# A change to a kernel

A Trainium2 kernel in raw Bass. Each change is traced through the code before it is run; then its result is given, and at the end why.

## The inputs

From the reference program:

~~~python
D_MODEL = 1024
BATCH = 1
SEQ = 512
DEPTH = 2
EPS = 1e-6
HEAD_DIM = 64
Q_BLOCK = 128
LRU_WIDTH = 512
LRU_BLOCKS = 8
LRU_BLOCK = LRU_WIDTH // LRU_BLOCKS
CONV_WIDTH = 4
LRU_C = 8.0
NSA_HEADS = 8
NSA_KV_GROUPS = 2
NSA_HPG = NSA_HEADS // NSA_KV_GROUPS
CMP_LEN = 32
CMP_STRIDE = 16
CMP_HIDDEN = 128
SLC_LEN = 64
SLC_TOPN = 8
WIN = 512
FORCE_SCORE = 1e4
DSA_HEADS = 16
DSA_KV_HEADS = 2
DSA_HPG = DSA_HEADS // DSA_KV_HEADS
IDX_HEADS = 8
IDX_DIM = 64
IDX_TOPK_MAX = 256
D_FF = -(-8 * D_MODEL // (3 * 256)) * 256
NSA_Q = NSA_HEADS * HEAD_DIM
NSA_KV = NSA_KV_GROUPS * HEAD_DIM
IN0_SIZES = (LRU_WIDTH, LRU_WIDTH, NSA_Q, NSA_KV, NSA_KV, NSA_KV, NSA_KV, NSA_KV, NSA_KV, NSA_HEADS * 3)
IN0 = sum(IN0_SIZES)
MIX0 = LRU_WIDTH + NSA_Q
IN1_SIZES = (DSA_HEADS * HEAD_DIM, DSA_KV_HEADS * HEAD_DIM, DSA_KV_HEADS * HEAD_DIM, IDX_HEADS * IDX_DIM, IDX_DIM, IDX_HEADS)
IN1 = sum(IN1_SIZES)
MIX1 = DSA_HEADS * HEAD_DIM
A_WIDTH = D_MODEL // 2
CHUNK = 128
BLOCK = 128
def setup_inputs(seed=0):
    out = dict(first_inputs(seed))
    for name, value in second_inputs(seed + 1).items():
        if name != "x":
            out[name + "_2"] = value
    return out
def setup_inputs(seed=0):
    import zlib
    import numpy as np
    out = dict(_drawn_inputs(seed))
    spreads = {}
    factors = {'l0_norm_mix': 3.32,
     'l0_norm_ffn': 2.95,
     'l0_mod_b': 2.993,
     'l0_conv_b': 4.936,
     'l0_lru_ba': 8.0,
     'l0_lru_bx': 8.0,
     'l0_cmp_pe_k': 7.447,
     'l0_cmp_w1_k': 2.783,
     'l0_cmp_w2_k': 2.684,
     'l1_norm_mix': 3.877,
     'l1_norm_ffn': 2.92,
     'l1_mod_b': 4.042,
     'even_norm_g_2': 3.423,
     'even_b_in_2': 3.221,
     'even_v_ln_g_2': 8.0,
     'even_v_ln_b_2': 8.0,
     'even_b_s_2': 6.364,
     'even_conv_b_2': 3.26,
     'even_conv_ln_g_2': 16.002,
     'even_conv_ln_b_2': 16.433,
     'odd_norm_g_2': 8.0,
     'ffn_norm_g_2': 3.054,
     'ffn_conv_b_2': 3.133,
     'final_norm_g_2': 8.092}
    for name, (base, spread) in spreads.items():
        noise = np.random.default_rng([zlib.crc32(name.encode()), seed]).standard_normal(out[name].shape)
        drawn = base * np.exp(spread * noise) if base else spread * noise
        out[name] = jnp.asarray(drawn.astype(out[name].dtype))
    for name, factor in factors.items():
        out[name] = (out[name] * factor).astype(out[name].dtype)
    return out
~~~

## The kernel

This version passes the check below. Parts that the changes do not touch are left out, as marked.

~~~python
from contextlib import ExitStack
import numpy as np
import concourse.bass as bass
from concourse import mybir
F32 = mybir.dt.float32
F32R = mybir.dt.float32r
ALU = mybir.AluOpType
ACT = mybir.ActivationFunctionType
AX_X = mybir.AxisListType.X
P = 128
D = 1024
T = 512
KB = D // P
QB = T // P
HD = 64
SCALE = HD ** -0.5
EPS = 1e-6
NEG = -1e30
TAKEN = -3e38
FF = 2816
FC = FF // P
PARTS = (8, 8, 6)
LRU = 512
LC = LRU // P
CMP_LEN, CMP_STRIDE, NCMP = 32, 16, (T - 32) // 16 + 1
TOPK = 128
IDX_HEADS = 8
TAPS_LRU, TAPS_CONV, TAPS_FFN = 4, 31, 3
RING = 4
LRU_C = 8.0
IDX_SCALE = HD ** -0.5
HIGHEST = 3e38
AHEAD = 2
FFN_PANELS = 2 * FC + KB * len(PARTS)
P_KC, P_VC = 0, 1
P_AX = 2
P_Q0 = P_AX + LC
P_AGATE = P_Q0 + 4
P_KS, P_KW, P_VS, P_VW = range(P_AGATE + LC, P_AGATE + LC + 4)
# ... lines 40 to 50 stand in the diff
P_U = P_V2 + 4
P_OUT2 = P_U + 4
P_TAP = P_AG + 4
TAPS_WITH = {P_TAP + _n: taps for _n, taps in enumerate((2, 2, 2, 2, 2, 4, 2, 4, 4, 2))}
POOL_TAPS = sum(TAPS_WITH.values())
PE_TAPS = 18
DONE_ORDER = (0, 3, 2, 1)
P_FFN2 = P_OUT2 + KB
P_Q3 = P_FFN2 + FFN_PANELS
P_K3 = P_Q3 + KB
P_V3 = P_K3 + KB
P_OUT3 = P_V3 + KB
P_FFN3 = P_OUT3 + KB
N_PANELS = P_FFN3 + FFN_PANELS
assert all(p % 2 == 0 for p in (P_VS, P_V1, P_V2, P_V3))
MOD = 6 * KB
BATCHES = KB // 2
MOD_FIRST = 4 * BATCHES
PAIRS = (2 * MOD - MOD_FIRST) // 2
MOD_UNTIL = P_FFN0 + 2 * (2 * 8 + KB)
def block_freed(m, w):
    return BATCHES + 2 * m + w - 1
PAIR_AT = {}
for _p in range(MOD_UNTIL):
    if _p % 2 and _p != P_OUT0 + 1 or _p in (8, P_AGATE, 14, 16):
        PAIR_AT[_p] = len(PAIR_AT)
assert len(PAIR_AT) == PAIRS and P_FFN0 % 2 == 0
# ... lines 78 to 92 left out
def build(nc, A):
    with ExitStack() as ctx:
        base = (nc.sbuf_base + 63) // 64 * 64
        place = [base]
        def sb(name, shape, dt=F32, at=None):
            size = int(np.prod(shape[1:])) * 4
# ... lines 99 to 104 left out
        bank = [ctx.enter_context(nc.psum_tensor(f"bank{n}", [P, 512], F32)) for n in range(8)]
# ... lines 106 to 109 left out
        h_hi = sb("h_hi", [P, KB, T], F32R)
        h_lo = sb("h_lo", [P, KB, T], F32R)
# ... lines 112 to 190 left out
        q1 = g("q1", [P, KB, T], 0)
        qi = g("qi", [P, 4, T], 16)
        kiT = g("kiT", [P, T], 24)
        k1 = sb("k1", [P, T], at=mx)
# ... lines 195 to 239 left out
        bank_free = sem("bank_free")
# ... lines 241 to 264 left out
        score_ready = sem("score_ready")
# ... lines 266 to 306 left out
        relu_ready = sem("relu_ready")
        idx_added = sem("idx_added")
        idx_pool_added = sem("idx_pool_added")
# ... lines 310 to 352 left out
        first, second = (h_hi, h_lo), (g_hi, g_lo)
# ... lines 354 to 380 left out
        def q_of(run, pair, b):
            i, c, _ = pair
            return (q0, q1, q3)[run][rows_of(b), c, P * i:P * i + P]
        def k_of(run, pair, b):
# ... lines 385 to 388 left out
            return k1[rows_of(b), 0:n] if run == 1 else k3[rows_of(b), c, 0:n]
# ... lines 390 to 401 left out
        INDEX = [(i, c) for i in reversed(range(1, QB)) for c in range(IDX_HEADS // 2)]
        FIRST_INDEX = IDX_HEADS // 2
        GROUP = (4, 2, 2)
        GROUPS = [N_PAIR // size for size in GROUP]
        OT_AT = [sum(GROUPS[:run]) for run in range(3)]
        FIRST_OUT = (4, 0, 0)
        def group_of(run, n):
            return n // GROUP[run]
        def group_ended(run, n):
            return n >= 0 and n % GROUP[run] == GROUP[run] - 1
        def blocks_of(run, n, of):
            i = PAIRS1[n][0]
            both = sorted(TURNS[0] if i in TURNS[0] else TURNS[1])
            assert both[0] == min(PAIRS0[n][0], PAIRS0[n ^ 1][0])
            return of[:, both[0]:both[1] + 1:both[1] - both[0], :]
        def place_in_group(run, n):
            i = (PAIRS0, PAIRS1, PAIRS1)[run][n][0]
            return P * (1 if i >= QB // 2 else 0)
        def group_bank(run, n):
            return bank[4 + group_of(run, n) % 2]
        def row_of(n, b, w):
            return prob[:, PROB_SLOT[n % PROB_STEPS], b, 0:w]
        def out_block(run, n, of):
            k = FIRST_OUT[run] + (PAIRS0, PAIRS1, PAIRS1)[run][n][1]
            return blocks_of(run, n, of[:, k, :].rearrange("p (i t) -> p i t", i=QB))
        def out_landed(run, k):
# ... lines 428 to 434 stand in the diff
            fixed = max(EARLY[run], 1)
            return bank[4 + b] if n < fixed else bank[own[(2 * (n - fixed) + b) % len(own)]]
        @block.sync
        def _(sp_):
            def load_raw(p, slot=None, after=None):
                if after is not None:
                    sp_.wait_ge(lo_ready, after)
                sp_.dma_start(raw[:, p % RING if slot is None else slot, :], A["panels"][p])\
                    .then_inc(raw_landed[p % RING if slot is None else slot], 16)
            def load_block(w, b, after=None):
                if after is not None:
                    sp_.wait_ge(mod_summed, after)
                sp_.dma_start(modraw[:, w, :], A["blocks"][b]).then_inc(mod_landed[w], 16)
            def load_first(n):
                sp_.dma_start(first_mods[n][:, :, :], A["first"][n]).then_inc(first_landed[n], 16)
            sp_.dma_start(cols[:, :], A["cols"]).then_inc(consts_landed, 16)
            sp_.dma_start(x[:, :, :], A["x"]).then_inc(x_landed, 16)
            load_first(0)
            for p in range(3):
                load_raw(p)
            for n in range(1, BATCHES):
                load_first(n)
            load_raw(3)
            for w in range(2):
                load_block(w, w)
            for p in range(P_FFN0):
# ... lines 461 to 481 left out
        def _(pool):
# ... lines 483 to 505 left out
            def recurrence_low(c):
                pool.wait_ge(y_hi, c + 1)
                of = (2, 3, 0, 1)[c]
                pool.tensor_tensor(h_lo[:, of, :], ya[:, of, :], h_hi[:, of, :].bitcast(F32), ALU.subtract).then_inc(y_lo, 1)
# ... lines 510 to 516 left out
            split_from(P_OUT0 + RING, P_Q1 - P_OUT0)
            for p in range(P_Q1, P_OUT1):
                split_lo(p + RING, (p + RING) % RING)
                for n in (2 * (p - P_Q1), 2 * (p - P_Q1) + 1):
                    if n < 2 * len(INDEX) - IDX_HEADS:
                        i, hh = INDEX[(n + IDX_HEADS) // 2][0], n % IDX_HEADS
# ... lines 523 to 528 left out
            split_from(P_OUT1 + RING, P_AG - P_OUT1 - RING)
# ... lines 530 to 546 left out
        def _(pe):
# ... lines 548 to 562 left out
            def by_k(p, m_hi, m_lo, ready, ks):
                for k in ks:
                    pe.wait_ge(h_lo_ready, ready + k + 1)
                    for slot in range(p % RING, p % RING + 3):
                        if k == 0:
                            pe.wait_ge(lo_ready, p + slot - p % RING + 1)
                            if p >= RING:
                                pe.wait_ge(bank_free, p + slot - p % RING - RING + 1)
# ... lines 571 to 575 left out
            def panel(p, slot, m_hi, m_lo, nk=KB, moving=None):
                pe.wait_ge(lo_ready, p + 1)
                if not isinstance(p, int) or p >= RING:
                    pe.wait_ge(bank_free, p - RING + 1)
                for k in range(nk):
                    if moving is not None:
                        pe.wait_ge(moving[0], moving[1] + k + 1)
                    wh, wl = w_hi[:, slot, P * k:P * k + P], w_lo[:, slot, P * k:P * k + P]
                    m = three(bank[slot][:, :], wh, wl, m_hi[:, k, :], m_lo[:, k, :], k == 0, k == nk - 1)
                m.then_inc(panel_done, 1)
            def token_panels(p, beside=None):
                pe.wait_ge(lo_ready, p + 2)
                pe.wait_ge(bank_free, p - RING + 2)
                slot = p % RING
                m_hi, m_lo = second if p >= P_V3 else first
                for j in range(QB):
                    out = bank[slot + j // 2][:, 2 * P * (j % 2):2 * P * (j % 2) + 2 * P]
                    for k in range(KB):
                        wh, wl = w_hi[:, slot:slot + 2, P * k:P * k + P], w_lo[:, slot:slot + 2, P * k:P * k + P]
                        th, tl = m_hi[:, k, P * j:P * j + P], m_lo[:, k, P * j:P * j + P]
                        m = three(out, th, tl, wh, wl, k == 0, k == KB - 1)
                    if j == QB - 1:
                        m.then_inc(panel_done, 2)
                    if beside is not None:
                        beside(j)
            def panels(p0, n, m_hi, m_lo, nk=KB, moving=None):
                with pe.Fori(0, n // 4) as it:
                    for j in range(4):
                        panel(it * 4 + (p0 + j), (p0 + j) % RING, m_hi, m_lo, nk, moving if j == 0 else None)
                for p in range(p0 + n // 4 * 4, p0 + n):
                    panel(p, p % RING, m_hi, m_lo, nk)
            def two_first(p, m_hi, m_lo, size, f):
                for ks in (range(size - 1), range(size - 1, size)):
                    for q in (p, p + 1):
                        at = q % RING
                        if ks[0] == 0:
                            pe.wait_ge(lo_ready, q + 1)
                            pe.wait_ge(bank_free, q - RING + 1)
# ... lines 614 to 646 left out
            def ffn(layer, p0, r):
                f, p = FC * layer, p0
                up, down = UP_FROM[layer], DOWN_FROM[layer]
                for n, size in enumerate(PARTS):
                    begun = 0
                    if n == 0 and r in FOLDED:
                        panel(p, p % RING, *up, moving=(h_lo_ready, KB * H_OF[r]))
                        column_sums(r)
                        panel(p + 1, (p + 1) % RING, *up)
                        spread(r, bank[5], QB)
                        begun = 2
                    elif n == 0:
                        by_k(p, *up, KB * H_OF[r], range(KB))
                        panel(p + 3, (p + 3) % RING, *up)
                        begun = 4
                    panels(p + begun, 2 * size - begun, *up)
                    p += 2 * size
                    if layer == 1 and n == len(PARTS) - 1:
                        panels(p, KB, *down, size, moving=(f_lo_ready, f))
                    else:
                        two_first(p, *down, size, f)
                        panels(p + 2, KB - 2, *down, size)
                    p += KB
                    f += size
            def attention(run, p_out, last_panels=None):
                pairs_, at = (PAIRS0, PAIRS1, PAIRS1)[run], N_PAIR * run
                def scores(n):
# ... lines 674 to 679 stand in the diff
                        pe.wait_ge(masked_ready, 2 * (at + n) + 2 - len(SCORE_BANKS[run]))
                    w = P * (pairs_[n][0] + 1)
                    for b in range(2):
                        pe.matmul(score_bank(run, n, b)[:, 0:w], q_of(run, pairs_[n], b), k_of(run, pairs_[n], b),
                                  start=True, stop=True).then_inc(score_ready, 1)
                def turn(n):
                    pe.wait_ge(weights_ready, at + n + 1)
                    for b, copied in enumerate((pt_even, pt_odd)):
                        if n:
                            pe.wait_ge(copied, at + n)
                        for j in range(pairs_[n][0] + 1):
                            m = pe.transpose(bank[2 + b][:, P * j:P * j + P],
                                             prob[:, PROB_SLOT[n % PROB_STEPS], b, P * j:P * j + P], ident[:, :])
                        m.then_inc(pt_done, 1)
                def values(n):
                    g, out, at_col = group_of(run, n), group_bank(run, n), place_in_group(run, n)
                    if n % GROUP[run] == 0 and g >= 2:
                        pe.wait_ge(ot_lo, OT_AT[run] + g - 1)
                    i, c, br = pairs_[n]
                    if run == 0 and n % GROUP[run] == 0:
                        for b in range(2):
                            pe.matmul(out[rows_of(b), 0:2 * P].rearrange("p (i t) -> p i t", i=2),
                                      vdiag[:, 2 * (c % 2) + b, :], blocks_of(run, n, cpT[:, c // 2, :, :]),
                                      start=True, stop=False)
                    pe.wait_ge(pt_even, at + n + 1)
                    pe.wait_ge(pt_odd, at + n + 1)
# ... lines 706 to 711 left out
                def out_part(p, ks):
                    slot, (m_hi, m_lo) = p % RING, OUT_IN[run]
                    if ks[0] == 0:
                        pe.wait_ge(lo_ready, p + 1)
                        pe.wait_ge(bank_free, p - RING + 1)
# ... lines 717 to 736 left out
                for p in (p_out, p_out + 1):
                    out_part(p, range(KB - 1))
                for p in (p_out, p_out + 1):
# ... lines 740 to 751 left out
            by_k(0, h_hi, h_lo, 0, (0, 1, 2, 3))
            first_batch(2)
            first_batch(3)
            by_k(0, h_hi, h_lo, 0, (4, 5, 6, 7))
# ... lines 756 to 770 left out
            def gate_products():
                pe.wait_ge(gate_split, 2)
                for k in range(KB):
                    m = three(bank[5][0:24, :], wg_hi[:, k, :], wg_lo[:, k, :], h_hi[:, k, :], h_lo[:, k, :],
# ... lines 775 to 803 left out
            for p in range(3, P_VS):
                panel(p, p % RING, h_hi, h_lo)
# ... lines 806 to 820 left out
                    pe.wait_ge(lsig_ready, 4)
                    hidden_and_gates_turned()
                elif p == 9:
                    pe.wait_ge(hid_copied, 1)
                    second_layer()
                elif p == 10:
                    pe.wait_ge(cmp_ready, 1)
                    pe.wait_ge(bank_free, P_AGATE)
                    compressed_scores()
                elif p == 11:
                    pe.wait_ge(cs_added, 1)
                    lru_gates(2)
                elif p == 12:
                    pe.wait_ge(lsig_ready, 6)
                    lru_gates(3)
                elif p == 14:
                    pe.wait_ge(lsig_ready, 8)
                    pe.wait_ge(cscaled, 1)
                    compressed_turned()
            def last_panels(beside):
                token_panels(P_VS, beside)
                pe.wait_ge(bank_free, P_OUT0)
            attention(0, P_OUT0, last_panels)
            for p in range(P_OUT0 + 2, P_OUT0 + KB):
                panel(p, p % RING, h_hi, h_lo)
            rstd(1)
            ffn(0, P_FFN0, 1)
# ... lines 848 to 856 stand in the diff
                    pe.wait_ge(relu_ready, 2 * m - 2)
                for b in range(2):
# ... lines 859 to 871 stand in the diff
            ffn(1, P_FFN1, 3)
            for k_range in (range(KB - 1), range(KB - 1, KB)):
                for p in (P_AG, P_AG + 1):
                    slot = p % RING
                    if k_range[0] == 0:
                        pe.wait_ge(lo_ready, p + 1)
                        pe.wait_ge(bank_free, p - RING + 1)
                    for k in k_range:
                        pe.wait_ge(h_lo_ready, KB * H_OF[5] + k + 1)
                        m = three(bank[slot][:, :], w_hi[:, slot, P * k:P * k + P], w_lo[:, slot, P * k:P * k + P],
                                  h_hi[:, k, :], h_lo[:, k, :], k == 0, k == KB - 1)
                    if k_range[0]:
                        m.then_inc(panel_done, 1)
            column_sums_twice()
            def k_blocks(p, ks, ready):
                slot = p % RING
                if ks[0] == 0:
                    pe.wait_ge(lo_ready, p + 1)
                    pe.wait_ge(bank_free, p - RING + 1)
                for k in ks:
                    if ready:
                        pe.wait_ge(y_lo, LC + k + 1)
                    m = three(bank[slot][:, :], w_hi[:, slot, P * k:P * k + P], w_lo[:, slot, P * k:P * k + P],
                              h_hi[:, k, :], h_lo[:, k, :], k == 0, k == KB - 1)
                    if k == KB - 1:
                        m.then_inc(panel_done, 1)
            k_blocks(P_AG + 2, range(4), False)
# ... lines 899 to 901 left out
            panels(P_AG + 3, 5, h_hi, h_lo)
            def taps_of_chunk3(ks):
                pe.wait_ge(diag_ready, 1)
                pe.wait_ge(rb4_ready, 1)
                pe.wait_ge(bank_free, P_V2)
# ... lines 907 to 917 left out
            token_panels(P_V2)
            taps_of_chunk3(range(9))
            token_panels(P_V2 + 2)
            taps_of_chunk3(range(9, PE_TAPS))
            for p in range(P_U, P_OUT2):
                panel(p, p % RING, h_hi, h_lo)
# ... lines 924 to 926 left out
            for c in range(4):
                pe.wait_ge(bank_free, P_U + c + 1)
# ... lines 929 to 957 left out
            panels(P_OUT2 + 4, KB - 4, h_hi, h_lo)
            ffn(2, P_FFN2, 7)
            for p in range(P_Q3, P_V3):
                panel(p, p % RING, g_hi, g_lo, moving=(h_lo_ready, KB * H_OF[8]) if p == P_Q3 else None)
# ... lines 962 to 965 left out
            token_panels(P_V3)
            for p in range(P_V3 + 2, P_OUT3 - 2, 2):
                token_panels(p)
            def last_panels(beside):
                token_panels(P_OUT3 - 2, beside)
                pe.wait_ge(bank_free, P_OUT3)
# ... lines 972 to 977 left out
        def _(act):
            def split_hi(p, slot=None, landed=None):
                if isinstance(p, int):
                    if p >= N_PANELS:
                        return
                    slot, landed = p % RING, 16 * (p // RING + 1)
                act.wait_ge(raw_landed[slot], landed)
                if not isinstance(p, int) or p >= RING:
                    act.wait_ge(panel_done, p - RING + 1)
                act.activation(w_hi[:, slot, :], raw[:, slot, :], ACT.Copy).then_inc(hi_ready, 1)
            def split_hi_loop(it, p):
                split_hi(it * 4 + p, p % RING, it * 16 + 16 * (p // RING + 1))
# ... lines 990 to 1001 left out
            def h_high(r):
                for k in range(KB):
                    if r == 0 and k == 4:
                        split_hi(3)
                    act.wait_ge(t_ready, KB * H_OF[r] + k + 1)
                    act.activation(h_hi[:, k, :], tn[:, k % 2, :], ACT.Identity, bias=shift(r, k)).then_inc(h_hi_ready, 1)
            def project(p0, r):
                for n in range(KB):
                    if n < KB - 1:
                        split_hi(p0 + n + RING)
                    act.wait_ge(bank_free, p0 + n + 1)
                    square(r, n, x[:, n, :])
                split_hi(p0 + KB - 1 + RING)
            def project_folded(p0, r):
                for n in range(KB):
                    act.wait_ge(bank_free, p0 + n + 1)
                    act.activation(FOLD_IN[r][0][:, n, :], x[:, n, :], ACT.Copy, scale=gain(r, n)).then_inc(h_hi_ready, 1)
# ... lines 1019 to 1023 left out
                    split_hi(p0 + n + RING)
            def ffn(layer, p0, r):
                f, p = FC * layer, p0
                for part, size in enumerate(PARTS):
                    with act.Fori(0, size // 2) as it:
                        for a in range(2):
# ... lines 1030 to 1039 left out
                            act.activation(DOWN_FROM[layer][0][:, it * 2 + a, :], prod[:, a, :], ACT.Copy).then_inc(f_hi_ready, 1)
# ... lines 1041 to 1060 left out
            def attention(run):
                pairs_, at = (PAIRS0, PAIRS1, PAIRS1)[run], N_PAIR * run
                def copy_even(n):
# ... lines 1064 to 1067 left out
                    act.activation(probT[:, 2 * (n % 2), 0:w], bank[2][:, 0:w], ACT.Copy).then_inc(pt_even, 1)
                    if odd_by_scalar(run, n):
                        act.wait_ge(pt_done, 2 * (at + n) + 2)
                        act.activation(probT[:, 2 * (n % 2) + 1, 0:w], bank[3][:, 0:w], ACT.Copy).then_inc(pt_odd, 1)
                def recurrence_high(c):
                    act.wait_ge(y_ready, c + 1)
                    of = (2, 3, 0, 1)[c]
                    act.activation(h_hi[:, of, :], ya[:, of, :], ACT.Copy).then_inc(y_hi, 1)
                def out_high(n):
                    act.wait_ge(pv_done, at + n + 1)
                    act.activation(out_block(run, n, OUT_IN[run][0]),
                                   group_bank(run, n)[:, 0:2 * P].rearrange("p (i t) -> p i t", i=2), ACT.Copy)\
# ... lines 1080 to 1102 left out
            for p in range(3):
                split_hi(p)
# ... lines 1105 to 1119 left out
            def copy_out(p):
                act.wait_ge(panel_done, p + 1)
                if p == P_Q0:
                    act.wait_ge(bank_free, P_Q0)
                if p < P_AGATE:
                    out = q0[:, p - P_Q0, :]
                elif p < P_KS:
                    out = ya[:, p - P_AGATE, :]
                else:
                    out = (ksT if p == P_KS else kwT)[:, :]
                act.activation(out, bank[p % RING][:, :], ACT.Copy).then_inc(bank_free, 1)
# ... lines 1131 to 1150 left out
            for p in range(P_OUT0):
                if p == 2:
                    act.wait_ge(small_landed, 16)
                    act.activation(wg_hi[:, :, :], w_small[:, :, :], ACT.Copy).then_inc(gate_split, 1)
# ... lines 1155 to 1168 left out
                elif p == 12:
                    act.wait_ge(cmax_ready, 1)
                    act.activation(cprob[:, :, :, :], cprob[:, :, :, :], ACT.Exp, scale=SCALE).then_inc(cexp_ready, 1)
                    lru_sigmoids(2)
                elif p == 13:
                    lru_sigmoids(3)
                elif p == 15:
                    act.wait_ge(cpt_done, 1)
                    for half in range(2):
                        act.activation(cpT[:, half, :, :], bank[4 + half][:, :].rearrange("p (i t) -> p i t", i=QB), ACT.Copy)\
                            .then_inc(cpt_copied, 1)
                    lru_decays((2, 3))
                elif p == 16:
                    act.wait_ge(bank_free, P_AGATE + LC)
                    for c in range(LC):
                        act.activation(ya[:, c, :], ya[:, c, :], ACT.Gelu_apprx_tanh).then_inc(agelu_ready, 1)
                if P_Q0 <= p < P_VS:
                    copy_out(p)
                if p == P_VS:
                    exponentials(0, 0)
                split_hi(p + RING)
            act.wait_ge(panel_done, P_OUT0)
            attention(0)
            project(P_OUT0, 1)
            take_root(1)
            h_high(1)
# ... lines 1195 to 1201 stand in the diff
                row = irel[:, n % 4, 0:P * (i + 1)]
                act.wait_ge(idx_done, n + 1)
                if 4 <= n < IDX_HEADS + 4:
                    act.wait_ge(idx_added, n - 3)
                elif n >= 4:
                    act.wait_ge(idx_pool_added, n - IDX_HEADS - 3)
                act.activation(row, bank[4 + n % 4][:, 0:P * (i + 1)], ACT.Relu, scale=IDX_SCALE).then_inc(relu_ready, 1)
# ... lines 1209 to 1219 stand in the diff
                        index_relu(n)
            attention(1)
            act.dma_start(wsT[:, :, :], A["wsT"]).then_inc(layer2_landed, 16)
            act.dma_start(rows[:, :, :], A["rows"]).then_inc(layer2_landed, 16)
            act.dma_start(bs[:, :, :], A["bs"]).then_inc(layer2_landed, 16)
            project(P_OUT1, 3)
            take_root(3)
            h_high(3)
            ffn(1, P_FFN1, 3)
            take_root(4)
            act.wait_ge(scaled_ready, 1)
            act.activation(root[:, 3 * QB:4 * QB], root[:, 2 * QB:3 * QB], ACT.Sqrt, bias=EPS, scale=1.0 / D)\
                .then_inc(root_ready, 1)
            act.wait_ge(rstd_ready, 5)
            act.activation(rb4[:, :], bank[5][:, :], ACT.Copy).then_inc(rb4_ready, 1)
            def make_taps(p):
                for k in taps_beside(p):
                    if k == 1:
                        act.wait_ge(pad_ready, 1)
                    if k > 2:
                        act.wait_ge(tap_added, k - 2)
                    act.activation(tapped[:, k % 2, :], pad[:, 1, k:k + T], ACT.Copy, scale=col("cconv", 4 * k + 1))\
                        .then_inc(tap_made, 1)
            for c in range(4):
                split_hi(P_AG + 2 * c + RING)
                make_taps(P_AG + 2 * c)
                p = P_AG + 2 * c + 1
                act.wait_ge(panel_done, p + 1)
                if c >= 2:
                    act.wait_ge(bank_free, p - 3)
                act.wait_ge(gate_scaled, c + 1)
                act.activation(sg[:, c % 2, :], bank[p % RING][:, :], ACT.Sigmoid, bias=col("bgg", c)).then_inc(sg_ready, 1)
                split_hi(p + RING)
                make_taps(p)
                if c == 1:
                    for k in range(PE_TAPS):
                        m = act.activation(diag(k), ident[:, :], ACT.Copy, scale=col("cconv", 4 * k + 3))
                    m.then_inc(diag_ready, 1)
            for p in range(P_V2, P_U):
                split_hi(p + RING)
                if p < P_U - 1:
                    make_taps(p)
            act.wait_ge(bank_free, P_U)
# ... lines 1263 to 1266 left out
            act.activation(cout[:, 3, :], bank[PE_TAP_BANK][:, :], ACT.Copy).then_inc(chunk3_ready, 1)
            make_taps(P_U - 1)
            for c in range(4):
                split_hi(P_U + c + RING)
                make_taps(P_U + c)
            for c in range(4):
                act.wait_ge(bank_free, P_U + c + 1)
                act.activation(u2[:, c, :], u2[:, c, :], ACT.Gelu_apprx_tanh, bias=col("bu", c)).then_inc(u_ready, 1)
            for c in range(4):
                act.wait_ge(y_ready, LC + c + 1)
                act.activation(h_hi[:, c, :], ysp[:, c % 2, :], ACT.Copy).then_inc(y_hi, 1)
# ... lines 1278 to 1284 left out
            for c in range(4):
                act.wait_ge(cn_ready, c + 1)
                act.activation(h_hi[:, 4 + c, :], ysp[:, c % 2, :], ACT.Silu, bias=col("clnb", c))
# ... lines 1288 to 1293 left out
            for p in range(P_Q3, P_V3):
# ... lines 1295 to 1300 left out
                for half in range(4):
                    of = half ^ 1
                    m = act.activation(rot[32 * half:32 * half + 32, n % 2, :], bank[p % RING][32 * of:32 * of + 32, :],
                                       ACT.Copy)
# ... lines 1305 to 1307 left out
                split_hi(p + RING)
            for p in range(P_V3, P_OUT3):
# ... lines 1310 to 1312 left out
                split_hi(p + RING)
# ... lines 1314 to 1323 left out
        def _(dve):
# ... lines 1325 to 1327 left out
            def copy_out(p, out):
                panel_ready(p)
                dve.tensor_copy(out, bank[p % RING][:, :]).then_inc(bank_free, 1)
            def tokens_of(p, half):
                return bank[p % RING + half][:, :].rearrange("p (j n) -> p j n", j=2)
            def copy_tokens(p, out, at, times=None):
                panel_ready(p + 1)
                for half in range(2):
                    to = out[:, 2 * half:2 * half + 2, at:at + 2 * P]
                    if times is None:
                        dve.tensor_copy(to, tokens_of(p, half)).then_inc(bank_free, 1)
                    else:
                        each = times[:, 2 * half:2 * half + 2].rearrange("p (j o) -> p j o", o=1)
                        dve.tensor_tensor(to, tokens_of(p, half), each.broadcast_to((P, 2, 2 * P)), MUL)\
                            .then_inc(bank_free, 1)
# ... lines 1343 to 1381 left out
            def norm_h(r, after_rstd=None):
# ... lines 1383 to 1386 left out
                def low(k):
                    dve.wait_ge(h_hi_ready, at + k + 1)
                    dve.scalar_tensor_tensor(out=h_lo[:, k, :], in0=tn[:, k % 2, :], scalar=shift(r, k),
                                             in1=h_hi[:, k, :].bitcast(F32), op0=ADD, op1=SUB).then_inc(h_lo_ready, 1)
# ... lines 1391 to 1400 left out
            def add_x(p, n, scale_by):
                panel_ready(p)
                dve.scalar_tensor_tensor(out=x[:, n, :], in0=bank[p % RING][:, :], scalar=scale_by, in1=x[:, n, :],
                                         op0=MUL, op1=ADD).then_inc(bank_free, 1)
# ... lines 1405 to 1452 left out
            def ffn(layer, p0, r):
# ... lines 1454 to 1459 left out
                for part, size in enumerate(PARTS):
                    dve.drain()
                    with dve.Fori(0, size // 2) as it:
                        for a in range(2):
                            pg, pu = p + 2 * a, p + 2 * a + 1
                            if layer < 2:
# ... lines 1466 to 1470 left out
                                dve.sem_inc(bank_free, 2)
                            else:
                                n_col = it * 2 + (f - FC * layer + a)
                                conv3(layer, it, pg, 0, cgate[:, a, :], n_col).then_inc(bank_free, 1)
                                dve.drain()
                                dve.sem_inc(cgate_ready, 1)
                                conv3(layer, it, pu, 1, cval[:, :], n_col).then_inc(bank_free, 1)
# ... lines 1478 to 1636 left out
            def first_h(n):
# ... lines 1638 to 1651 left out
                for k in (2 * n, 2 * n + 1):
                    dve.wait_ge(h_hi_ready, k + 1)
                    dve.scalar_tensor_tensor(out=h_lo[:, k, :], in0=tn[:, k % 2, :], scalar=shift(0, k),
                                             in1=h_hi[:, k, :].bitcast(F32), op0=ADD, op1=SUB).then_inc(h_lo_ready, 1)
# ... lines 1656 to 1756 left out
            for p in range(P_OUT0):
                if p in (P_KC, P_VC):
# ... lines 1759 to 1762 left out
                    dve.sem_inc(bank_free, 1)
# ... lines 1764 to 1776 left out
                if P_AX <= p < P_Q0:
                    copy_out(p, axp[:, p - P_AX, TAPS_LRU - 1:])
                    lru_conv(p - P_AX)
                elif p == P_VW:
                    invert(0, 0)
                    dve.wait_ge(bank_free, P_VS)
                    copy_tokens(P_VS, vtok0, 0)
                if p == 3:
                    dve.memset(kdiag[:, :], 0.0)
                    dve.memset(vdiag[:, :, :], 0.0)
                elif p == 10:
                    lru_scan(0)
                elif p == 12:
                    lru_scan(1)
                elif p == 16:
                    dve.wait_ge(masks_landed, 16)
                    masked(0, 0, 0)
                    masked(0, 0, 1)
                    lru_scan(2)
                    lru_scan(3)
                    recurrence_gated(2)
                    recurrence_gated(3)
            attention(0)
            project(0, P_OUT0, 1)
            set_gains(1)
            norm_h(1)
            sum_mods(P_FFN0 + 1)
            ffn(0, P_FFN0, 1)
# ... lines 1805 to 1818 stand in the diff
                w = P * (i + 1)
                score = iacc[:, i - 1, 0:w]
                dve.wait_ge(relu_ready, n + 1)
                dve.drain()
                dve.scalar_tensor_tensor(out=score, in0=irel[:, n % 4, 0:w], scalar=small[:, i, hh:hh + 1],
                                         in1=mask[:, i, 0:w] if hh == 0 else score, op0=MUL, op1=ADD)\
                    .then_inc(idx_added, 1)
            dve.drain()
            picks = [(i, n) for i in reversed(range(1, QB)) for n in range(TOPK // 8)]
            def pick():
                i, n = picks.pop(0)
                if n == 0 and i < QB - 1:
                    dve.wait_ge(idx_pool_added, IDX_HEADS * (QB - 1 - i))
                score, best = iacc[:, i - 1, 0:P * (i + 1)], top8[:, n % 3, :]
                dve.max(best, score)
                dve.drain()
                dve.match_replace(out=score, in_to_replace=best, in_values=score, imm_value=TAKEN)
                dve.drain()
                if n == TOPK // 8 - 1:
                    dve.tensor_scalar(mask[:, i, 0:P * (i + 1)], score, TAKEN / 1.5, NEG, ALU.is_gt, MUL)
            for _n in range(PICKED_FIRST):
                pick()
            dve.drain()
            attention(1, pick if picks else None, len(picks))
            project(1, P_OUT1, 3)
            norm_h(3)
            ffn(1, P_FFN1, 3)
# ... lines 1846 to 1884 left out
            for c in range(4):
# ... lines 1886 to 1895 left out
                dve.sem_inc(bank_free, 2)
# ... lines 1897 to 1900 left out
            for p in (P_V2, P_V2 + 2):
                at = P * (p - P_V2)
                panel_ready(p + 1)
                for j in range(QB):
# ... lines 1905 to 1907 left out
                    if j % 2:
                        m.then_inc(bank_free, 1)
# ... lines 1910 to 1933 left out
            for c in range(4):
                panel_ready(P_U + c)
                dve.tensor_tensor(u2[:, c, :], bank[(P_U + c) % RING][:, :], rb[:, :], MUL).then_inc(bank_free, 1)
                if c < 3:
                    conv_taps(4, (0, 2, 3))
            def mix_low(c):
                dve.wait_ge(y_hi, LC + c + 1)
                dve.tensor_tensor(h_lo[:, c, :], ysp[:, c % 2, :], h_hi[:, c, :].bitcast(F32), SUB).then_inc(y_lo, 1)
# ... lines 1942 to 1975 left out
            def conv_low(c):
                dve.wait_ge(y_hi, LC + 4 + c + 1)
                dve.tensor_tensor(h_lo[:, 4 + c, :], ysp[:, c % 2, :], h_hi[:, 4 + c, :].bitcast(F32), SUB)\
# ... lines 1979 to 2003 left out
            for p in range(P_Q3, P_V3):
# ... lines 2005 to 2007 left out
                dve.tensor_tensor(out, bank[p % RING][:, :], rope[:, 0, :], MUL).then_inc(bank_free, 1)
# ... lines 2009 to 2029 left out
def panel_arrays(w):
    kb, nb = w.shape[0] // P, w.shape[1] // P
    out = np.zeros((nb, P, KB, P), np.float32)
    out[:, :, 0:kb] = w.reshape(kb, P, nb, P).transpose(2, 1, 0, 3)
    return out.reshape(nb, P, KB * P)
def pairs(w, n_pairs):
    return np.ascontiguousarray(w.reshape(w.shape[0], 2, n_pairs, HD).transpose(0, 2, 1, 3).reshape(w.shape[0], -1))
def rows_by_pairs(w, n_pairs):
    return pairs(w.T, n_pairs).T
def ffn_panels(wg, wu, wd):
    g, u, out, at = panel_arrays(wg), panel_arrays(wu), [], 0
    for size in PARTS:
        both = np.stack([g[at:at + size], u[at:at + size]], axis=1).reshape(2 * size, P, KB * P)
        out += [both, panel_arrays(wd[P * at:P * (at + size)])]
        at += size
    return out
def laid_out(a):
    f = {k: np.asarray(v) for k, v in a.items()}
    w = f["l0_w_in"]
    n = {"gate": 0, "ax": 512, "q": 1024, "kc": 1536, "vc": 1664, "ks": 1792, "vs": 1920, "kw": 2048, "vw": 2176, "g": 2304}
    parts = [panel_arrays(w[:, n[k]:n[k] + P]) for k in ("kc", "vc")]
    parts += [panel_arrays(w[:, 512:1024]), panel_arrays(pairs(w[:, 1024:1536], 4)), panel_arrays(w[:, 0:512])]
    parts += [panel_arrays(w[:, n[k]:n[k] + P]) for k in ("ks", "kw", "vs", "vw")]
    w = f["l0_w_out"]
    parts += [panel_arrays(np.concatenate([w[0:LRU], rows_by_pairs(w[LRU:], 4)]))]
    parts += ffn_panels(f["l0_ffn_wg"], f["l0_ffn_wu"], f["l0_ffn_wd"])
    w = f["l1_w_in"]
# ... lines 2057 to 2065 stand in the diff
    parts += [np.stack([za[8:12], za[12:16]], axis=1).reshape(8, P, KB * P), za[4:8], za[0:4],
              panel_arrays(f["even_w_out_2"][0])]
    up, down = f["ffn_w_up_2"], f["ffn_w_down_2"]
    parts += ffn_panels(up[0][:, 0:FF], up[0][:, FF:], down[0])
    parts += [panel_arrays(f["odd_w_qkv_2"][0]), panel_arrays(f["odd_w_o_2"][0])]
    parts += ffn_panels(up[1][:, 0:FF], up[1][:, FF:], down[1])
    out = {"panels": np.concatenate(parts)}
    assert out["panels"].shape[0] == N_PANELS
    mods = np.concatenate([panel_arrays(f["l0_mod_w"]), panel_arrays(f["l1_mod_w"])])
    out["first"] = np.stack([mods[[2 * n, 2 * n + 1, KB + 2 * n, KB + 2 * n + 1]] for n in range(BATCHES)]).transpose(0, 2, 1, 3)
    by_row = np.concatenate([f["l0_mod_w"].T, f["l1_mod_w"].T]).reshape(2 * MOD, P, D)
    out["blocks"] = by_row[MOD_FIRST:]
    out["crow"] = np.broadcast_to(f["c"], (P, D))
    def c(v_):
        v_ = v_.reshape(-1, P)
        return v_.T
    b_in = f["even_b_in_2"][0]
    named = {
        "c": c(f["c"]), "g0mix": c(f["l0_norm_mix"]), "g0ffn": c(f["l0_norm_ffn"]), "g1mix": c(f["l1_norm_mix"]),
        "g1ffn": c(f["l1_norm_ffn"]), "modb": np.concatenate([c(f["l0_mod_b"]), c(f["l1_mod_b"])], axis=1),
        "lconv": c(f["l0_conv_w"]), "lconvb": c(f["l0_conv_b"]), "ba": c(f["l0_lru_ba"]), "bx": c(f["l0_lru_bx"]),
        "lam": c(f["l0_lru_lambda"]), "final1": c(f["final_norm"]), "even": c(f["even_norm_g_2"]), "bu": c(b_in[0:512]),
        "bga": c(b_in[1024:1536]), "bgg": c(b_in[1536:2048]), "cconv": c(f["even_conv_w_2"][0]),
        "cconvb": c(f["even_conv_b_2"]), "clng": c(f["even_conv_ln_g_2"]), "clnb": c(f["even_conv_ln_b_2"]),
        "odd": c(f["odd_norm_g_2"]), "ffn2": c(f["ffn_norm_g_2"][0]), "ffn3": c(f["ffn_norm_g_2"][1]),
        "fw2": c(f["ffn_conv_w_2"][0]), "fb2": c(f["ffn_conv_b_2"][0]), "fw3": c(f["ffn_conv_w_2"][1]),
        "fb3": c(f["ffn_conv_b_2"][1]), "final2": c(f["final_norm_g_2"]),
    }
    out["cols"] = np.concatenate([named[k] for k in COLS], axis=1)
# ... lines 2095 to 2099 left out
    w1 = np.stack([f["l0_cmp_w1_k"], f["l0_cmp_w1_v"]]).reshape(2, CMP_LEN, HD, P).transpose(0, 2, 1, 3)
    out["w1"] = w1.reshape(2, HD, 2, CMP_STRIDE, P).transpose(2, 1, 0, 3, 4).reshape(P, 2, CMP_STRIDE, P)
    out["w2"] = np.stack([f["l0_cmp_w2_k"], f["l0_cmp_w2_v"]], axis=1)
    pe_ = np.stack([f["l0_cmp_pe_k"].T, f["l0_cmp_pe_v"].T], axis=1)
    out["pe"] = np.concatenate([pe_, pe_])
    lru = np.zeros((2, HD, 2, LC, HD), np.float32)
# ... lines 2106 to 2110 left out
    rows = np.stack([b_in[512:1024], f["even_v_ln_g_2"][0], f["even_v_ln_b_2"][0]])
    out["rows"] = np.broadcast_to(rows, (P, 3, 512))
    bs = f["even_b_s_2"][0].reshape(4, 2, 1, P)
    out["bs"] = np.broadcast_to(bs, (4, 2, HD, P)).transpose(1, 2, 0, 3).reshape(P, 4, P)
    t, k = np.arange(T)[:, None], np.arange(T)[None, :]
    by_block = lambda m: m.astype(np.float32).reshape(QB, P, -1).transpose(1, 0, 2)
    out["causal"] = by_block(np.where(k <= t, 0.0, NEG))
# ... lines 2118 to 2120 left out
    out["dilated"] = by_block(np.where(seen > 0, np.log(np.maximum(seen, 1)) / SCALE, NEG))
    ends = np.arange(NCMP) * CMP_STRIDE + CMP_LEN - 1
    cm = np.full((T, 32), NEG)
    cm[:, 0:NCMP] = np.where(ends[None, :] <= t, 0.0, NEG)
    out["cmask"] = by_block(cm)
    half = HD // 2
    inv = np.float32(10000.0) ** (-np.arange(half, dtype=np.float32) / np.float32(half))
    angle = np.arange(T, dtype=np.float32)[None, :] * inv[:, None]
    cos, sin = np.cos(angle), np.sin(angle)
    out["rope"] = np.stack([np.concatenate([cos] * 4), np.concatenate([-sin, sin] * 2)], axis=1).astype(np.float32)
    out["ident"] = np.eye(P, dtype=np.float32)
    return {k_: np.ascontiguousarray(v_) for k_, v_ in out.items()}
def kernel(**inputs):
# ... lines 2134 to 2143 left out
    return np.ascontiguousarray(out.reshape(D, T).T.reshape(1, T, D))
~~~

## The check

Each version is built for the chip and then run in the instruction-level simulator with its race detector on. The run must end, and the outputs must be finite and agree with the reference within bounds. A version can fail by a data race, a semaphore race, a deadlock, NaN or inf, wrong values, a read of memory that it has not written, or a refusal by the build. The simulator fills memory that was never written with NaN and refuses most reads of bytes that still belong to an earlier tile.

## Change 1, to the kernel above

~~~diff
--- before.py
+++ after.py
@@ -40,11 +40,11 @@
 P_OUT0 = P_VW + 1
 P_FFN0 = P_OUT0 + KB
 P_QI = P_FFN0 + FFN_PANELS
-P_V1 = P_QI + 4
-P_KI = P_V1 + 2
-P_Q1 = P_KI + 1
-P_K1 = P_Q1 + KB
-P_OUT1 = P_K1 + 1
+P_KI = P_QI + 4
+P_K1 = P_KI + 1
+P_V1 = P_K1 + 1
+P_Q1 = P_V1 + 2
+P_OUT1 = P_Q1 + KB
 P_FFN1 = P_OUT1 + KB
 P_AG = P_FFN1 + FFN_PANELS
 P_V2 = P_AG + 8
@@ -428,7 +428,7 @@
             return OT_AT[run] + GROUPS[run] // 2 + k - FIRST_OUT[run] + 1
         def odd_by_scalar(run, n):
             return run == 0 and n % 2 == 0 or run == 1 and n < N_PAIR // 2
-        SCORE_BANKS = ((0, 1, 6, 7), (0, 1, 6, 7), (6, 7, 0, 1))
+        SCORE_BANKS = ((0, 1, 6, 7), (6, 7, 0, 1), (6, 7, 0, 1))
         PROB_SLOT = (0, 2, 3, 1)
         def score_bank(run, n, b):
             own = SCORE_BANKS[run]
@@ -674,6 +674,8 @@
                     if run == 0 and n == 0:
                         pe.wait_ge(bank_free, P_VS)
                         pe.wait_ge(cpt_copied, 2)
+                    if run == 1 and n == 2:
+                        pe.wait_ge(bank_free, p_out)
                     if 0 < n < EARLY[run]:
                         pe.wait_ge(masked_ready, 2 * at + 2 * n)
                     elif n > max(EARLY[run], 1):
@@ -848,9 +850,8 @@
             rstd(2)
             by_k(P_QI, h_hi, h_lo, KB * H_OF[2], range(KB))
             panel(P_QI + 3, (P_QI + 3) % RING, h_hi, h_lo)
-            token_panels(P_V1)
             panel(P_KI, P_KI % RING, h_hi, h_lo)
-            pe.wait_ge(bank_free, P_Q1)
+            panel(P_K1, P_K1 % RING, h_hi, h_lo)
             def index_scores(m):
                 i, c = INDEX[m]
                 if m >= 2:
@@ -859,13 +860,15 @@
                     rows_ = slice(HD * b, HD * b + HD)
                     pe.matmul(bank[4 + 2 * (m % 2) + b][:, 0:P * (i + 1)], qi[rows_, c, P * i:P * i + P],
                               kiT[rows_, 0:P * (i + 1)], start=True, stop=True).then_inc(idx_done, 1)
-            for m in range(FIRST_INDEX):
+            pe.wait_ge(bank_free, P_K1)
+            for m in range(2):
+                index_scores(m)
+            token_panels(P_V1)
+            for m in range(2, FIRST_INDEX):
                 index_scores(m)
             for p in range(P_Q1, P_OUT1):
                 panel(p, p % RING, h_hi, h_lo)
-                if FIRST_INDEX + p - P_Q1 < len(INDEX):
-                    index_scores(FIRST_INDEX + p - P_Q1)
-            pe.wait_ge(bank_free, P_OUT1)
+                index_scores(FIRST_INDEX + p - P_Q1)
             attention(1, P_OUT1)
             panels(P_OUT1 + 2, KB - 2, h_hi, h_lo)
             rstd(3)
@@ -1195,7 +1198,7 @@
             ffn(0, P_FFN0, 1)
             take_root(2)
             h_high(2)
-            for p in range(P_QI, P_Q1):
+            for p in range(P_QI, P_V1):
                 split_hi(p + RING)
             def index_relu(n):
                 i, hh = INDEX[n // 2][0], n % IDX_HEADS
@@ -1209,11 +1212,17 @@
                 if n >= IDX_HEADS:
                     act.drain()
                     act.activation(row, row, ACT.Copy, scale=small[:, i, hh:hh + 1]).then_inc(idx_scaled, 1)
-            for n in range(IDX_HEADS):
+            for n in range(4):
+                index_relu(n)
+            for p in range(P_V1, P_Q1):
+                split_hi(p + RING)
+            for n in range(4, IDX_HEADS):
                 index_relu(n)
             for p in range(P_Q1, P_OUT1):
                 act.wait_ge(panel_done, p + 1)
-                act.activation(q1[:, p - P_Q1, :] if p < P_K1 else k1[:, :], bank[p % RING][:, :], ACT.Copy).then_inc(bank_free, 1)
+                if p == P_Q1:
+                    act.wait_ge(bank_free, P_Q1)
+                act.activation(q1[:, p - P_Q1, :], bank[p % RING][:, :], ACT.Copy).then_inc(bank_free, 1)
                 split_hi(p + RING)
                 for n in (IDX_HEADS + 2 * (p - P_Q1), IDX_HEADS + 2 * (p - P_Q1) + 1):
                     if n < 2 * len(INDEX):
@@ -1805,14 +1814,15 @@
             set_gains(2)
             set_gains(3)
             norm_h(2)
-            for p in range(P_QI, P_V1):
+            for p in range(P_QI, P_KI):
                 copy_out(p, qi[:, p - P_QI, :])
+            copy_out(P_KI, kiT[:, :])
+            copy_out(P_K1, k1[:, :])
             panel_ready(P_V1 + 1)
             for half in range(2):
                 both = tokens_of(P_V1, half)
                 dve.tensor_copy(small[:, 2 * half:2 * half + 2, 0:IDX_HEADS], both[:, :, P:P + IDX_HEADS])
                 dve.tensor_copy(v1t[:, 2 * half:2 * half + 2, :], both[:, :, 0:P]).then_inc(bank_free, 1)
-            copy_out(P_KI, kiT[:, :])
             dve.drain()
             for n in range(IDX_HEADS):
                 i, hh = QB - 1, n
@@ -2057,9 +2067,9 @@
     ki = w[:, 1792:1856]
     index_weights = np.zeros((D, P), np.float32)
     index_weights[:, 0:IDX_HEADS] = w[:, 1856:1864]
-    parts += [panel_arrays(w[:, 1280:1792]), panel_arrays(w[:, 1152:1280]), panel_arrays(index_weights),
-              panel_arrays(np.concatenate([ki, ki], axis=1)),
-              panel_arrays(pairs(w[:, 0:1024], KB)), panel_arrays(w[:, 1024:1152]), panel_arrays(rows_by_pairs(f["l1_w_out"], KB))]
+    parts += [panel_arrays(w[:, 1280:1792]), panel_arrays(np.concatenate([ki, ki], axis=1)), panel_arrays(w[:, 1024:1152]),
+              panel_arrays(w[:, 1152:1280]), panel_arrays(index_weights),
+              panel_arrays(pairs(w[:, 0:1024], KB)), panel_arrays(rows_by_pairs(f["l1_w_out"], KB))]
     parts += ffn_panels(f["l1_ffn_wg"], f["l1_ffn_wu"], f["l1_ffn_wd"])
     w = f["even_w_in_2"][0]
     za = panel_arrays(w)
~~~

### Trace

1. The hunks, in order.
 - Panel constants: KI, K1, V1 and Q1 are reordered.
 - `SCORE_BANKS[1]` goes from (0,1,6,7) to (6,7,0,1).
 - `scores` gains a `bank_free` wait at run 1, n == 2.
 - The PE layer-1 projection: K1 moves forward, index scores 0 and 1 come before the V1 token panels, `pe.wait_ge(bank_free, P_Q1)` becomes `P_K1`, and `pe.wait_ge(bank_free, P_OUT1)` before `attention(1, ...)` is removed.
 - ACT: splits and relus are reordered, the k1 copy leaves, and a `bank_free` wait is added at P_Q1.
 - DVE: kiT and k1 are copied before V1.
 - Host: the panel order.

2. Constants. P_OUT0 = 18, P_FFN0 = 26, FFN_PANELS = 44 + 24 = 68, P_QI = 94. Now P_KI = 98, P_K1 = 99, P_V1 = 100, P_Q1 = 102 and P_OUT1 = 110; before, Q1 was 101 and K1 109. P_OUT1 stays at 110, so every later constant is unchanged. The assert for an even P_V1 holds. The host list gives QI(4), KI, K1, V1, index weights, Q1(8), OUT1, which matches.

3. Does the V1 pair find its slots and banks? `token_panels(100)` uses slots 0 and 1 and banks 0 and 1, which held panels 96 and 97. It waits `bank_free` >= 98, which DVE's qi copies supply in order. `lo_ready` >= 102 needs split 101. ACT's first loop (p = 94..99) splits 98..103; split 103 needs `panel_done` >= 100, which is K1. Closed.

4. Is there a cycle around the relus? PE computes 98 and 99, waits `bank_free` >= 99 (KI copied, hence qi and kiT written), then issues m = 0, 1 into banks 4..7. ACT runs relus 0..3 on `idx_done` 1..4, then split 104, which needs `panel_done` >= 101 from the token panels that follow m = 1 on PE. m = 2 waits `relu_ready` >= 2. Relu 4 waits `idx_added` >= 1, after DVE has copied V1. No edge runs backwards.

5. Do `bank_free` increments from two engines mix? DVE increments for 94..101; ACT starts at 102 only after `act.wait_ge(bank_free, P_Q1)`, which is 102, so DVE is finished. That wait also places DVE's `small` copies before ACT's scaled relus, because the later `v1t` copies carry the increments. Pool's range: `split_from(P_OUT0 + RING, P_Q1 - P_OUT0)` now ends at 105 and its loop continues at 106; its 8 trips give n = 0..15, the 16 pool additions. This closes.

6. Who writes k1 before `scores` reads it? `copy_out(P_K1, k1[:, :])` brings `bank_free` to 100. Panel 109 on PE waits for 109 - 4 + 1 = 106, so k1 and q1 chunks 0..3 are in place when attention starts. What else lives at `mx` is in left-out lines, and so are the entries of `PAIRS1`.

7. Which banks do the first scores of run 1 use? `score_bank` returns `bank[4 + b] if n < fixed`, with `fixed = max(EARLY[run], 1)`, at least 1. So n = 0 always writes banks 4 and 5. EARLY itself is left out; if it is at most 1, n = 1 writes banks 6 and 7, and n = 2 writes 0 and 1 behind the new wait for 110, which frees panels 108 and 109. The moved wait is sound for banks 0 and 1.

8. The removed wait also stood before n = 0. Who still reads banks 4 and 5 there? INDEX has 3 × 4 = 12 entries. PE's loop p = 102..109 issues m = 4..11. m = 10 writes bank 4 + 2·0 + b, banks 4 and 5; m = 11 writes 6 and 7. ACT reads them in `index_relu`: n = 20 and 21 from banks 4 and 5, n = 22 and 23 from 6 and 7.

9. ACT's loop by hand. p = 102: copy, split 106, relus 8 and 9. p = 106: relus 16 and 17. p = 108: copy, split 112, relus 20 and 21. p = 109: copy (`bank_free` = 110), split 113, relus 22 and 23. In the earlier order there were nine trips, 101..109, and relus 22 and 23 came at p = 108, before the copy of 109. So `bank_free` >= 110 then covered every relu; now relus 22 and 23 follow it.

10. What does PE wait for between m = 10 and `scores(0)`? Panel 109 waits `lo_ready` >= 110 and `bank_free` >= 106; m = 11 waits `relu_ready` >= 2·11 - 2 = 20, relus 0..19 only. In `scores`, n = 0 of run 1 meets neither the run 0 clause, nor the n == 2 clause, nor `0 < n`, nor `n > max(EARLY[run], 1)`. It therefore issues with no further wait, while relus 20 and 21 may still be reading banks 4 and 5.

11. Can an indirect edge close it? Split 109 happens at ACT's p = 105, earlier than relu 20; Pool's `lo_ready` for 109 comes from that. Relu 20 also waits `idx_pool_added` >= 9, so Pool can delay it freely. No printed wait implies `relu_ready` >= 22. The attention driver's order is in left-out lines (717 to 736), but the unchanged parts relied on the deleted wait.

12. n = 1, if EARLY[1] is at most 1: it has no wait either, as 1 > 1 is false, and writes banks 6 and 7. Relus 22 and 23 there come after the copy of panel 109. PE reaches these scores directly after m = 11. The Trainium skill's PSUM page says a TensorE write and a ScalarE read on one bank and quadrant at once raise a collision, with no arbitration in hardware. Even the later wait for 110 would not cover these two relus.

13. Weighing. The panel order, splits, V1 banks and `bank_free` sequence hold. The fault is the lost order between the last index relus (ACT reading banks 4..7) and the first scores of run 1 (PE writing the same banks); for n = 0 it follows from printed lines on every schedule. The forecast is an unordered PSUM access reported as a data race, ahead of any spoiled index scores.

Verdict before the run: it fails with a data race (chance of passing: 8 in 100).

### Result

The version failed with a data race.

~~~text
PsumBankConflict: PSUM bank conflict (core 0): PE WRITE(bank4) and the earlier Activation READ(bank4) both use PSUM bank 4, partitions 0-31, and nothing orders them: the earlier instruction is Activation instruction #428 and engine PE is only synchronized with Activation instructions through #424.
Prior Instruction I-11909 : ACT Activation wait:S[idx_pool_added]>=9 out=[dt.float32@irel_123_set:[[2048, 128], [1, 256]]] in=[dt.float32@bank4_set:[[512, 128], [1, 256]], 0, 0.125, 0] func=ActivationFunctionType.Relu  update:S[relu_ready]++1
Current Instruction I-4155 :  PE Matmult out=[dt.float32@bank4_set:[[512, 128], [1, 512]]] in=[dt.float32@k1_120_set:[[512, 64], [1, 512]], dt.float32@q1_117_set+384:[[4096, 64], [1, 128]]] start_tensor_calc=True stop_tensor_calc=True tile_size=(64, 128) tile_position=(0, 0)  update:S[score_ready]++1
~~~

## Trying a fix

Steps 8 to 10 already found this fault. The message confirms it: PE matmul I-4155, reading `k1` and `q1` at +384, writes bank4, while ACT Relu I-11909 (#428, `idx_pool_added` >= 9, so n = 20) reads it; PE is synchronized only through #424. Step 12 gives the same slip for banks 6 and 7.

~~~diff
--- before.py
+++ after.py
@@ -675,4 +675,6 @@
                         pe.wait_ge(bank_free, P_VS)
                         pe.wait_ge(cpt_copied, 2)
+                    if run == 1 and n < 2:
+                        pe.wait_ge(relu_ready, 2 * len(INDEX) - 2 + 2 * n)
                     if run == 1 and n == 2:
                         pe.wait_ge(bank_free, p_out)
~~~

`relu_ready` >= 22 places relus 20 and 21 before n = 0 writes banks 4 and 5; 24 places relus 22 and 23 before n = 1, hence before any use of banks 6 and 7. ACT raises all 24 counts before `attention(1)`, and PE has already issued m = 11, so no cycle appears. The remaining risk is a second fault behind the first: whatever shares `mx` with the earlier `k1` copy, or the left-out attention driver. The odds favour a pass. Chance of passing: 82 in 100.

The patched version passed the check.

The passing run confirms that the two waits restore the missing order; the patched version was not run on a chip. The patch cures the fault: each wait counts relus that read the banks. It keeps the panel order, but gives up part of the overlap: relus 22 and 23 follow the copy of panel 109, so only the scores of `n == 0` can still precede it. The wait for banks 6 and 7 was not tested alone, and its need at `n == 1` rests on the left-out `EARLY`.

## Why change 1 failed

The deciding rule is in the check's message and in the PSUM page of the Trainium skill: accesses of two engines to one bank and quadrant must be ordered. Before the change, `pe.wait_ge(bank_free, P_OUT1)` protected these banks indirectly, because ACT ran its last relus ahead of the copy that it counted.

The skill's page says that the hardware does not arbitrate, so an overlap raises an error and spoils reads. A write that merely lands before the read replaces the index scores. Harm on a chip depends on timing.

The trace in hindsight. The trace reached the real cause, and steps 8 to 10 decided it; they hold. Step 12's second pair, relus 22 and 23 against `n == 1` in banks 6 and 7, rests on `EARLY[1]` being at most 1, which is left out. The message does not name that pair, and the patched version orders it with the wait for 24. Step 11 also leaned on the left-out attention driver; the message bears it out for `n == 0` only. The patched version also supports the panel order and the `bank_free` sequence closed in steps 3 to 5.

To carry over. When a wait on one counter is removed or delayed, list every earlier read and write it covered through the other engine's program order, such as relus ahead of a counted copy, and recount that coverage after reordering that engine's loop.
